# A change to a kernel

A Trainium2 kernel in raw Bass for eight cores. Each change is traced through the code before it is run; then its result is given, and at the end why.

## The inputs

From the reference program:

~~~python
D_MODEL = 1024
BATCH = 16
SEQ = 256
DEPTH = 1
DEC_BATCH = 8
DEC_SEQ = 2048
PAST_LEN = 512
GRID_W = 64
EPS = 1e-6
A_HEADS = 4
A_HEAD_DIM = 128
A_WIDTH = A_HEADS * A_HEAD_DIM
CHUNK = 128
MLA_HEADS = 4
QK_NOPE = 128
QK_ROPE = 64
V_HEAD = 128
B_WIDTH = MLA_HEADS * V_HEAD
Q_RANK = 256
KV_RANK = 128
AXIS_PAIRS = QK_ROPE // 4
ROPE_THETA = 10000.0
Q_BLOCK = 128
ATTN_SCALE = 1.0 / math.sqrt(QK_NOPE + QK_ROPE)
IN_WIDTHS = (A_WIDTH, A_WIDTH, A_WIDTH, Q_RANK, KV_RANK, QK_ROPE, B_WIDTH)
IN_WIDTH = 3 * A_WIDTH + Q_RANK + KV_RANK + QK_ROPE + B_WIDTH
MIX_WIDTH = A_WIDTH + B_WIDTH
def setup_inputs(seed: int = 0) -> dict:
    key = jax.random.key(seed)
    ks = jax.random.split(key, 20)
    def nrm(k, shape, scale=1.0):
        return jax.random.normal(k, shape, jnp.float32) * scale
    return {
        'x_prompt': nrm(ks[0], (BATCH, SEQ, D_MODEL)),
        'x_sample': nrm(ks[1], (DEC_BATCH, DEC_SEQ, D_MODEL)),
        'cache_ckv': nrm(ks[2], (DEC_BATCH, DEPTH, PAST_LEN, KV_RANK)),
        'cache_krope': nrm(ks[3], (DEC_BATCH, DEPTH, PAST_LEN, QK_ROPE)),
        'c': nrm(ks[4], (DEC_BATCH, D_MODEL)),
        'c_ctx': nrm(ks[5], (D_MODEL,)),
        'norm_g': 1.0 + nrm(ks[6], (DEPTH, D_MODEL), 0.02),
        'w_ada': nrm(ks[7], (DEPTH, D_MODEL, 3 * D_MODEL), D_MODEL ** -0.5),
        'b_ada': nrm(ks[8], (DEPTH, 3 * D_MODEL), 0.01),
        'w_in': nrm(ks[9], (DEPTH, D_MODEL, IN_WIDTH), D_MODEL ** -0.5),
        'w_s': nrm(ks[10], (DEPTH, A_HEADS, CHUNK, CHUNK), CHUNK ** -0.5),
        'b_s': nrm(ks[11], (DEPTH, A_HEADS, CHUNK), 0.02),
        'g_v': 1.0 + nrm(ks[12], (DEPTH, A_HEADS, A_HEAD_DIM), 0.02),
        'q_norm_g': 1.0 + nrm(ks[13], (DEPTH, Q_RANK), 0.02),
        'w_uq': nrm(ks[14], (DEPTH, Q_RANK, MLA_HEADS * (QK_NOPE + QK_ROPE)), Q_RANK ** -0.5),
        'kv_norm_g': 1.0 + nrm(ks[15], (DEPTH, KV_RANK), 0.02),
        'w_ukv': nrm(ks[16], (DEPTH, KV_RANK, MLA_HEADS * (QK_NOPE + V_HEAD)), KV_RANK ** -0.5),
        'w_o': nrm(ks[17], (DEPTH, MIX_WIDTH, D_MODEL), MIX_WIDTH ** -0.5),
        'final_g': 1.0 + nrm(ks[18], (D_MODEL,), 0.02),
    }
~~~

## The kernel

This version passes the check below. Parts that the changes do not touch are left out, as marked.

~~~python
import contextlib
import math
import numpy as np
import concourse.bass as bass
import concourse.mybir as mybir
from concourse.bass_utils import run_bass_kernel_spmd
F32 = mybir.dt.float32
BF16 = mybir.dt.bfloat16
AF = mybir.ActivationFunctionType
ALU = mybir.AluOpType
AX = mybir.AxisListType
NCORES = 8
D = 1024
TS = 2048
TP = 256
PAST = 512
EPS = 1e-6
ATTN_SCALE = 1.0 / math.sqrt(192.0)
NKEY = TS + PAST
NG = 5
NB = 4
NCH = NKEY // 128
W_COLS = {"ck": (1536, 448), "v": (512, 512), "u": (0, 512), "ga": (1024, 512), "gb": (1984, 512)}
W_ORDER = ("v", "u", "ck", "ga", "gb")
def group_plan(g):
    nxt = g + 1 < NG
    if g == 0:
        out = [("v", 0, t) for t in range(4)] + [("u", 0, h) for h in range(4)] + [("wprep",)]
        out += [("ck", 0, t) for t in range(4)] + [("ckr", 0), ("vr", 0), ("xsq", 1, 0), ("xsq", 1, 1)]
        out += [("ga", 0, 0), ("ga", 0, 1), ("ga", 0, 2), ("ctq", 0), ("ga", 0, 3), ("ctk", 0), ("xsq", 1, 2),
                ("xsq", 1, 3), ("xrs", 1), ("qr", 0, 0), ("gb", 0, 0), ("q", 0, 0), ("gb", 0, 1), ("q", 0, 1),
                ("gb", 0, 2), ("qr", 0, 1), ("gb", 0, 3), ("mix", 0, 0), ("q", 0, 2), ("trk", 1, 0), ("mix", 0, 1),
                ("trk", 1, 1), ("q", 0, 3), ("mix", 0, 2), ("trk", 1, 2), ("mix", 0, 3), ("trk", 1, 3)]
        return out
    out = []
    if g == 1:
        out += [("ps", p, c, hh) for p in range(2) for c in range(2) for hh in range(2)]
    for t in range(4):
        out.append(("v", g, t))
        if g == 1 and t == 1:
            out += [("ppv", p, hh) for p in range(2) for hh in range(2)]
        if nxt and t > 0:
            out.append(("xsq", g + 1, t - 1))
    out.append(("ck", g, 0))
    if nxt:
        out += [("xsq", g + 1, 3), ("xrs", g + 1)]
    out += [("ck", g, 1), ("ck", g, 2), ("ck", g, 3), ("ckr", g), ("vr", g)]
    if g == 1:
        out += [("prs", p, hh) for p in range(2) for hh in range(2)]
    out += [("u", g, h) for h in range(4)]
    if g == 2:
        out.append(("cache",))
    out += [("ctq", g), ("ga", g, 0), ("ctk", g), ("ga", g, 1)]
    if g == 1:
        out += [("pvu", p, hh) for p in range(2) for hh in range(2)]
    out += [("q", g, 0), ("ga", g, 2), ("q", g, 1), ("ga", g, 3), ("qr", g, 0), ("gb", g, 0), ("q", g, 2),
            ("gb", g, 1), ("q", g, 3), ("trk", g + 1, 0), ("gb", g, 2), ("trk", g + 1, 1), ("qr", g, 1),
            ("gb", g, 3), ("mix", g, 0), ("trk", g + 1, 2), ("mix", g, 1), ("trk", g + 1, 3), ("mix", g, 2),
            ("mix", g, 3)]
    return [s for s in out if nxt or s[0] != "trk"]
PLAN_A = [("mod", kc) for kc in range(8)] + [("modx",)] + [("trk", 0, q) for q in range(4)]
# ... lines 62 to 67 left out
    def put(u, *steps):
        side.setdefault(u, []).extend(steps)
# ... lines 70 to 115 left out
PLAN_B = make_plan_b()
# ... lines 117 to 142 left out
TB = Tables()
def build_program():
    nc = bass.Bass("TRN2", target_bir_lowering=False)
    def din(name, shape):
        return nc.dram_tensor(name, list(shape), F32, kind="ExternalInput").ap()
    def dout(name, shape):
        return nc.dram_tensor(name, list(shape), F32, kind="ExternalOutput").ap()
# ... lines 150 to 156 left out
    w_sT_d, b_s_d, g_v_d = din("w_sT", [128, 512]), din("b_s", [1, 512]), din("g_v", [1, 512])
    qng_d = din("q_norm_gT", [128, 2])
    w_uqn_d, w_uqr_d = din("w_uqnT", [128, 1024]), din("w_uqr", [128, 512])
    kvg_d = din("kv_norm_g", [1, 128])
# ... lines 161 to 167 left out
    with contextlib.ExitStack() as st:
        def sb(name, shape, dt, stack=st):
            return stack.enter_context(nc.sbuf_tensor("s_" + name, list(shape), dt))
        def sem(name):
            return st.enter_context(nc.semaphore(name))
        QpT = sb("QpT", [128, NB * 2048], BF16)
        QrR = sb("QrR", [128, NB * 1024], BF16)
        QrU = sb("QrU", [128, NB * 1024], BF16)
        aout = sb("aout", [128, NB * 2048], BF16)
        sgb = sb("sgb", [128, NB * 2048], BF16)
        ckvT = sb("ckvT", [128, NKEY], BF16)
        ckv_tok = sb("ckv_tok", [128, NKEY], BF16)
        KrT = sb("KrT", [128, NKEY], BF16)
# ... lines 181 to 188 left out
        w_in = {k: sb("w_in_" + k, [128, 8 * W_COLS[k][1]], BF16, sa) for k in ("ck", "v", "u", "gb", "ga")}
        hT = [sb("hT%d" % i, [128, 8 * 512], BF16, sa) for i in range(2)]
# ... lines 191 to 203 left out
        g_v_bc = sb("g_v_bc", [128, 512], F32, sa)
        kvg_bc = sb("kvg_bc", [128, 128], F32, sa)
# ... lines 206 to 224 left out
        PT = [sb("PT%d" % i, [128, 1024], BF16, sv) for i in range(4)]
# ... lines 226 to 236 left out
        ada_st = [QpT[:, 0:4096].bitcast(F32), QpT[:, 4096:8192].bitcast(F32), QrR[:, :].bitcast(F32),
                  QrU[:, :].bitcast(F32), aout[:, 0:4096].bitcast(F32), aout[:, 4096:8192].bitcast(F32),
                  sgb[:, 0:4096].bitcast(F32), sgb[:, 4096:8192].bitcast(F32)]
        win_st = {"v": (ada_st[0], ada_st[1]), "u": (ada_st[2], ada_st[3]), "ck": (ada_st[4], ada_st[5]),
                  "ga": (ada_st[6], ada_st[7]), "gb": (ada_st[0], ada_st[1])}
        w_uqnT = ckvT[:, 0:1024]
        w_ukT = ckvT[:, 1024:1536]
        idf = rk[0]
        ropeA, ropeB = vt[2], vt[3]
        w_uqr = ckv_tok[:, 0:1024].bitcast(F32)
# ... lines 247 to 256 left out
        psA = [st.enter_context(nc.psum_tensor("p_A%d" % i, [128, 1024], F32)) for i in range(2)]
        psO = st.enter_context(nc.psum_tensor("p_O", [128, 1024], F32))
        psM = st.enter_context(nc.psum_tensor("p_M", [128, 1024], F32))
# ... lines 260 to 263 left out
        d_cv, d_small, d_csk, d_gv, d_kvg, d_uqr = (sem("d_cv"), sem("d_small"), sem("d_csk"), sem("d_gv"),
                                                    sem("d_kvg"), sem("d_uqr"))
# ... lines 266 to 268 left out
        d_win = {k: (sem("d_win_%s0" % k), sem("d_win_%s1" % k)) for k in W_ORDER}
# ... lines 270 to 278 left out
        e_ada, F_full, T_full, M_full, S_full, e_pv = (sem("e_ada"), sem("F_full"), sem("T_full"), sem("M_full"),
                                                       sem("S_full"), sem("e_pv"))
# ... lines 281 to 283 left out
        a_self, a_sc, a_cast, a_rx, a_ckq, a_rck, a_rv, a_prinv = (
            sem("a_self"), sem("a_sc"), sem("a_cast"), sem("a_rx"), sem("a_ckq"), sem("a_rck"), sem("a_rv"),
            sem("a_prinv"))
        a_exp, a_oc, a_rinv, a_ry = sem("a_exp"), sem("a_oc"), sem("a_rinv"), sem("a_ry")
        a_ysq = sem("a_ysq")
        v_self, v_const, v_mod, v_cast, v_xn, v_cqn, v_cko, v_rk, v_vs, v_vn, v_rope, v_pacc = (
            sem("v_self"), sem("v_const"), sem("v_mod"), sem("v_cast"), sem("v_xn"), sem("v_cqn"), sem("v_cko"),
            sem("v_rk"), sem("v_vs"), sem("v_vn"), sem("v_rope"), sem("v_pacc"))
# ... lines 292 to 299 left out
        def fbank(name):
            return banks[TB.F[name] % 6]
        def ffull(name):
            return TB.F[name]
        def fdone(name):
            return F_done[TB.F[name] % 6], TB.F[name] // 6 + 1
        def tdone(name):
            return T_done[TB.T[name] % 2], TB.T[name] // 2 + 1
        def tfull(name):
            return TB.T[name] + 1
        def mfull(name):
            return TB.M[name] + 1
        def mdone(name):
            return TB.M[name] + 1
        def x_tile(n):
            if n < 6:
                return xplace[n % 2]
            return xfar[n % 2] if n < 8 else xplace[n % 4]
        def x_landed(n):
            if n < 6:
                return d_x[n % 2], 16 * (n // 2 + 1)
            if n < 8:
                return d_xfar[n % 2], 16
            return d_x[n % 4], 16 * ((n - 4) // 4 + (3 if n % 4 < 2 else 0))
        def tok0(g, t):
            return (1536 if g == 0 else (g - 1) * 512) + t * 128
        def blk(g):
            return 3 if g == 0 else g - 1
        RX_N = {s: n + 1 for n, s in enumerate([s for s in PLAN_A if s[0] in ("xst", "xrs")])}
        ROPE_N = {}
        for _s in PLAN_A:
            if _s[0] == "qr" and _s[1] > 0:
                ROPE_N[_s] = len(ROPE_N)
        PS_N = {s: n for n, s in enumerate([s for s in PLAN_A if s[0] == "ps"])}
        def tensor_program(pe):
            def open_f(name):
                k = TB.F[name]
                if k >= 6:
                    pe.wait_ge(F_done[k % 6], k // 6)
                return banks[k % 6]
            def open_t(name):
                k = TB.T[name]
                if k >= 2:
                    pe.wait_ge(T_done[k % 2], k // 2)
                return tbank[k % 2]
            def open_m(name):
                k = TB.M[name]
                if k >= 2:
                    pe.wait_ge(M_done, k - 1)
                return mbank[k % 2]
            def need_w(key, g):
                if g == 0:
                    i = W_ORDER.index(key)
                    pe.wait_ge(v_cast, i + 1)
                    pe.wait_ge(a_cast, i + 1)
            def feature_major(step, key):
                _, g, h = step
                need_w(key, g)
                bank = open_f(step)
                for kc in range(8):
                    ins = pe.matmul(bank, lhsT=w_in[key][:, kc * 512 + h * 128:kc * 512 + (h + 1) * 128],
                                    rhs=hT[g % 2][:, kc * 512:(kc + 1) * 512], start=(kc == 0), stop=(kc == 7))
                ins.then_inc(F_full, 1)
            def token_major(step, key, n):
                _, g, t = step
                need_w(key, g)
                bank = open_f(step)
                for kc in range(8):
                    ins = pe.matmul(bank[:, 0:n], lhsT=hT[g % 2][:, kc * 512 + t * 128:kc * 512 + (t + 1) * 128],
                                    rhs=w_in[key][:, kc * n:(kc + 1) * n], start=(kc == 0), stop=(kc == 7))
                ins.then_inc(F_full, 1)
            for step in PLAN_A:
# ... lines 372 to 413 left out
                elif kind == "v":
                    g = step[1]
                    if step[2] == 0:
                        for q in range(4):
                            pe.wait_ge(*tdone(("trk", g, q)))
                    token_major(step, "v", 512)
                elif kind == "ck":
                    token_major(step, "ck", 448)
                elif kind in ("u", "ga", "gb"):
                    feature_major(step, kind)
                elif kind == "ctq":
# ... lines 425 to 441 left out
                elif kind == "q":
                    _, g, h = step
                    bank = open_f(step)
                    pe.wait_ge(*tdone(("ctq", g)))
                    for k2 in range(2):
                        ins = pe.matmul(bank, lhsT=w_qp[:, k2 * 512 + h * 128:k2 * 512 + (h + 1) * 128],
                                        rhs=cqnT[:, k2 * 512:(k2 + 1) * 512], start=(k2 == 0), stop=(k2 == 1))
# ... lines 449 to 473 left out
                        ins = pe.matmul(bank[:, h * 128:(h + 1) * 128], lhsT=vn[t][:, h * 128:(h + 1) * 128],
                                        rhs=w_sT[:, h * 128:(h + 1) * 128], start=False, stop=(h == 3))
                    ins.then_inc(F_full, 1)
                elif kind == "ps":
                    _, p, c, hh = step
                    bank = open_f(step)
                    if PS_N[step] == 0:
                        pe.wait_ge(*tdone(("ctk", 0)))
                        for h in range(4):
                            pe.wait_ge(*fdone(("q", 0, h)))
                        pe.wait_ge(*fdone(("qr", 0, 0)))
                        pe.wait_ge(*fdone(("qr", 0, 1)))
                    h = 2 * p + hh
                    for s in range(2):
                        k0 = tok0(0, 2 * s + c)
                        q0 = 3 * 2048 + h * 512 + s * 256
                        r0 = 3 * 1024 + p * 512 + s * 256
                        pe.matmul(bank[:, s * 256:(s + 1) * 256], lhsT=ckvT[:, k0:k0 + 128], rhs=QpT[:, q0:q0 + 256],
                                  start=True, stop=False)
                        ins = pe.matmul(bank[:, s * 256:(s + 1) * 256], lhsT=KrT[hh * 64:hh * 64 + 64, k0:k0 + 128],
                                        rhs=QrU[hh * 64:hh * 64 + 64, r0:r0 + 256], start=False, stop=True)
                    ins.then_inc(F_full, 1)
                elif kind == "ppv":
                    _, p, hh = step
                    bank = open_f(step)
                    pe.wait_ge(*fdone(("ps", p, 0, hh)))
                    pe.wait_ge(*fdone(("ps", p, 1, hh)))
                    for s in range(2):
                        for c in range(2):
# ... lines 503 to 552 left out
            for step in PLAN_B:
# ... lines 554 to 557 left out
                elif kind == "unit":
                    U = step[1]
# ... lines 560 to 623 left out
        def scalar_program(act):
            own = [0]
            def chained(ins):
                own[0] += 1
                ins.then_inc(a_self, 1)
                act.wait_ge(a_self, own[0])
            def rstd(c0, n, done, scale=1.0):
                chained(act.activation(out=ss[:, c0:c0 + n], in_=ss[:, c0:c0 + n], func=AF.Ln, bias=EPS,
                                   scale=scale))
                act.activation(out=rst[:, c0:c0 + n], in_=ss[:, c0:c0 + n], func=AF.Exp, scale=-0.5).then_inc(done, 1)
            act.wait_ge(d_cv, 16)
            act.activation(out=sc_f[:], in_=cv_f[:], func=AF.Silu).then_inc(a_sc, 1)
            def cast(key):
                i = W_ORDER.index(key)
                n = W_COLS[key][1]
                act.wait_ge(d_win[key][1], 16)
                act.activation(out=w_in[key][:, 4 * n:8 * n], in_=win_st[key][1][:, 0:4 * n],
                               func=AF.Copy).then_inc(a_cast, 1)
            for step in PLAN_A:
                kind = step[0]
# ... lines 644 to 679 left out
                elif kind == "v":
                    _, g, t = step
                    if g == 0 and t == 0:
                        cast("v")
                    if g == 0 and t == 3:
                        cast("u")
                    act.wait_ge(F_full, ffull(step))
                    if g > 0:
# ... lines 688 to 701 left out
                elif kind == "ck":
                    _, g, t = step
                    n = 4 * g + t
                    bank = fbank(step)
                    if g == 0 and t == 2:
                        cast("ga")
                    act.wait_ge(F_full, ffull(step))
                    if g > 0:
                        act.wait_ge(T_full, tfull(("ctq", g - 1)))
                    act.activation(out=cqn[t][:, 0:256], in_=bank[:, 0:256], func=AF.Square, scale=1.0 / 16.0,
                                   accum_out=ss[:, 20 + 2 * n:21 + 2 * n])
# ... lines 713 to 723 left out
                elif kind == "ga":
                    _, g, h = step
                    act.wait_ge(F_full, ffull(step))
                    if 4 * g + h >= 2:
                        act.wait_ge(v_tg, 4 * g + h - 1)
                    act.activation(out=sga[h % 2][:, :], in_=fbank(step), func=AF.Silu).then_inc(fdone(step)[0], 1)
                    if g == 0 and h == 1:
                        cast("gb")
                elif kind == "gb":
                    _, g, h = step
                    act.wait_ge(F_full, ffull(step))
                    if g == 0:
                        dst = p_sgb[:, h * 512:(h + 1) * 512]
                    else:
                        dst = sgb[:, blk(g) * 2048 + h * 512:blk(g) * 2048 + (h + 1) * 512]
                        act.wait_ge(v_cast, 5)
                        if g >= 2:
                            act.wait_ge(*fdone(("pvu", 1, 1)))
                        if g == 4:
                            act.wait_ge(v_xn, 20)
                    act.activation(out=dst, in_=fbank(step), func=AF.Silu).then_inc(fdone(step)[0], 1)
                elif kind == "ctq":
                    g = step[1]
                    act.wait_ge(T_full, tfull(("ctq", g)))
                    if g > 0:
                        act.wait_ge(F_full, ffull(("q", g - 1, 3)))
                    if g > 1:
                        act.wait_ge(F_full, ffull(("qs", g - 1, 1)))
                    act.activation(out=cqnT[:, :], in_=tbank[TB.T[("ctq", g)] % 2], func=AF.Copy).then_inc(
                        tdone(("ctq", g))[0], 1)
                elif kind == "q" and step[2] % 2 == 0:
                    _, g, h = step
                    act.wait_ge(F_full, ffull(step))
                    if g == 0:
                        act.wait_ge(v_cast, 5)
                    if g >= 2:
                        act.wait_ge(*fdone(("pvu", 1, 1)))
                    o = blk(g) * 2048 + h * 512
                    act.activation(out=QpT[:, o:o + 512], in_=fbank(step), func=AF.Copy).then_inc(fdone(step)[0], 1)
                elif kind == "qr" and step[1] > 0:
                    _, g, p = step
# ... lines 765 to 788 left out
            for step in PLAN_B:
                kind = step[0]
                if kind == "unit":
                    U = step[1]
# ... lines 793 to 827 left out
        def vector_program(dve):
            own = [0]
            def chained(ins):
                own[0] += 1
                ins.then_inc(v_self, 1)
                dve.wait_ge(v_self, own[0])
            dve.memset(ones_f[:], 1.0)
            dve.memset(ones_b[:], 1.0)
            dve.wait_ge(p_id, 1)
            dve.tensor_copy(out=ident_b[:], in_=idf[:, :]).then_inc(v_const, 1)
            def cast(key):
                n = W_COLS[key][1]
                dve.wait_ge(d_win[key][0], 16)
                dve.tensor_copy(out=w_in[key][:, 0:4 * n], in_=win_st[key][0][:, 0:4 * n]).then_inc(v_cast, 1)
            for step in PLAN_A:
                kind = step[0]
                if kind == "xst":
# ... lines 845 to 854 left out
                        n = 4 * g + t
                        dve.tensor_scalar_mul(out=xn[t][:], in0=x_tile(n),
                                              scalar1=rst[:, n:n + 1]).then_inc(v_xn, 1)
                elif kind == "mod":
                    kc = step[1]
                    if kc == 0:
                        dve.wait_ge(a_sc, 1)
                        dve.tensor_copy(out=sc_b[:], in_=sc_f[:]).then_inc(v_scf, 1)
                    dve.wait_ge(d_ada[kc], 16)
                    if kc >= 2:
                        dve.wait_ge(e_ada, kc - 1)
                    dve.tensor_copy(out=ada_b[kc % 2][:, 0:1024], in_=ada_st[kc][:, 0:1024]).then_inc(v_mc, 1)
                elif kind == "modx":
                    step = ("mod",)
# ... lines 869 to 922 left out
                elif kind == "v":
# ... lines 924 to 929 left out
                    dve.tensor_reduce(out=ss[:, 60 + 4 * n:64 + 4 * n],
                                      in_=sga[t % 2][:, :].rearrange("p (h d) -> p h d", d=128), op=ALU.add,
                                      axis=AX.X).then_inc(v_vs, 1)
                    if g == 0 and t == 3:
                        cast("ck")
                elif kind == "ckr":
                    g = step[1]
                    if g == 0:
                        cast("ga")
                    if g == 1:
                        dve.wait_ge(v_wqr, 1)
                    dve.wait_ge(a_rck, g + 1)
                    if g == 0:
                        dve.wait_ge(d_kvg, 16)
                    if g == 4:
                        dve.wait_ge(*fdone(("pvu", 1, 1)))
# ... lines 946 to 994 left out
                elif kind == "vr":
                    g = step[1]
                    dve.wait_ge(a_rv, g + 1)
                    for t in range(4):
                        n = 4 * g + t
                        dve.wait_ge(p_vg, n + 1)
                        if g > 0:
                            dve.wait_ge(F_full, ffull(("mix", g - 1, t)))
                        r = rst[:, 60 + 4 * n:64 + 4 * n].unsqueeze(2).broadcast_to([128, 4, 128])
                        dve.tensor_tensor(out=vn[t][:, :].rearrange("p (h d) -> p h d", d=128),
                                          in0=vt[t][:, :].rearrange("p (h d) -> p h d", d=128), in1=r,
                                          op=ALU.mult).then_inc(v_vn, 1)
                    if g == 0:
                        cast("gb")
                elif kind == "ctk":
                    g = step[1]
                    name = step
                    tb = tbank[TB.T[name] % 2]
                    dve.wait_ge(T_full, tfull(name))
                    if g == 1:
                        dve.wait_ge(F_full, ffull(("wprep", 1)))
                    k0 = tok0(g, 0)
                    dve.tensor_copy(out=ckvT[:, k0:k0 + 512], in_=tb[:, 0:512])
# ... lines 1018 to 1029 left out
                elif kind == "q" and step[2] % 2 == 1:
                    _, g, h = step
                    dve.wait_ge(F_full, ffull(step))
                    if g == 0:
                        dve.wait_ge(a_cast, 5)
                    if g >= 2:
                        dve.wait_ge(*fdone(("pvu", 1, 1)))
                    o = blk(g) * 2048 + h * 512
                    dve.tensor_copy(out=QpT[:, o:o + 512], in_=fbank(step)).then_inc(fdone(step)[0], 1)
                elif kind == "qr":
                    _, g, p = step
                    r0 = blk(g) * 1024 + p * 512
                    dve.wait_ge(F_full, ffull(step))
                    if g == 0:
                        dve.wait_ge(a_cast, 5)
                        dve.tensor_copy(out=QrU[:, r0:r0 + 512], in_=fbank(step)).then_inc(fdone(step)[0], 1)
                    else:
                        dve.wait_ge(v_vn, 4 * g + 4)
# ... lines 1048 to 1067 left out
                elif kind == "mix":
# ... lines 1069 to 1073 left out
                    else:
                        dst = aout[:, blk(g) * 2048:(blk(g) + 1) * 2048]
                        if g == 1:
                            dve.wait_ge(a_cast, 5)
                        if g == 2:
                            dve.wait_ge(F_full, ffull(("prs", 1, 1)))
                        if g == 4:
# ... lines 1081 to 1085 left out
                elif kind == "ppv":
                    _, p, hh = step
                    dve.wait_ge(*fdone(("ps", p, 0, hh)))
                    dve.wait_ge(*fdone(("ps", p, 1, hh)))
                    dve.wait_ge(a_cast, 5)
                    dve.tensor_tensor(out=pacc[2 * p + hh], in0=pPT[PS_N[("ps", p, 0, hh)]],
                                      in1=pPT[PS_N[("ps", p, 1, hh)]], op=ALU.add).then_inc(v_pacc, 1)
                elif kind == "pvu":
                    _, p, hh = step
# ... lines 1095 to 1102 left out
            for step in PLAN_B:
                kind = step[0]
                if kind == "unit":
                    U = step[1]
# ... lines 1107 to 1178 left out
        def gpsimd_program(pool):
# ... lines 1180 to 1190 left out
            for step in PLAN_A:
# ... lines 1192 to 1212 left out
                elif kind == "ckr":
                    g = step[1]
                    if g == 0:
                        pool.dma_start(out=csk[:, :], in_=csk_d).then_inc(d_csk, 16)
                        for i in (1, 2):
                            pool.dma_start(out=csq[i % 2][:, :],
                                           in_=csq_d[:, (i - 1) * 1024:i * 1024]).then_inc(d_csq[i % 2], 16)
# ... lines 1220 to 1247 left out
        def sync_program(sp):
            def load_x(n):
                if n in (6, 7):
                    sp.wait_ge(v_cast, 2)
                    sp.wait_ge(a_cast, 2)
                elif 2 <= n < 6:
                    sp.wait_ge(v_xn, n - 1)
                elif n in (10, 11):
                    sp.wait_ge(v_cast, 5)
                    sp.wait_ge(a_cast, 5)
                elif n >= 8:
                    sp.wait_ge(v_xn, n - 3)
                src = xp_d[n * 128:(n + 1) * 128, :] if n < 4 else xs_d[(n - 4) * 128:(n - 3) * 128, :]
                sp.dma_start(out=x_tile(n), in_=src).then_inc(x_landed(n)[0], 16)
            def load_ada(kc):
                sp.dma_start(out=ada_st[kc], in_=w_ada_d[kc * 128:(kc + 1) * 128, 0:2048]).then_inc(d_ada[kc], 16)
            def load_w(key):
                n = W_COLS[key][1]
                for i in range(2):
                    sp.dma_start(out=win_st[key][i][:, 0:4 * n],
                                 in_=w_in_d[key][:, i * 4 * n:(i + 1) * 4 * n]).then_inc(d_win[key][i], 16)
# ... lines 1269 to 1279 left out
            sp.dma_start(out=b_adaT[:], in_=b_adaT_d).then_inc(d_small, 16)
            sp.dma_start(out=norm_gT[:], in_=norm_gT_d).then_inc(d_small, 16)
            sp.dma_start(out=qng[:], in_=qng_d).then_inc(d_small, 16)
            sp.dma_start(out=w_uqr, in_=w_uqr_d).then_inc(d_uqr, 16)
            sp.wait_ge(e_ada, 2)
            load_w("v")
            sp.dma_start(out=g_v_bc[:], in_=g_v_d.partition_broadcast(128)).then_inc(d_gv, 16)
            sp.dma_start(out=kvg_bc[:], in_=kvg_d.partition_broadcast(128)).then_inc(d_kvg, 16)
            sp.wait_ge(e_ada, 4)
            load_w("u")
            sp.dma_start(out=w_uqn_st, in_=w_uqn_d).then_inc(d_uqn, 16)
            sp.dma_start(out=w_uk_st, in_=w_ukT_d).then_inc(d_uk, 16)
            sp.wait_ge(e_ada, 6)
            load_w("ck")
            sp.wait_ge(e_ada, 8)
            load_w("ga")
            load_x(4)
            load_x(5)
            sp.wait_ge(v_cast, 1)
            sp.wait_ge(a_cast, 1)
            load_w("gb")
            load_x(6)
            load_x(7)
            for step in PLAN_A:
                kind = step[0]
                if kind == "v" and step[2] == 0 and 0 < step[1] < NG - 1:
                    for t in range(4):
                        load_x(4 * (step[1] + 1) + t)
                elif kind == "ckr" and step[1] == 0:
                    for t in range(4):
                        sp.wait_ge(*fdone(("ck", 0, t)))
                        sp.dma_start(out=nckv_d[t * 128:(t + 1) * 128, :],
                                     in_=cko[:, t * 192:t * 192 + 128]).then_inc(d_ck, 16)
# ... lines 1313 to 1318 left out
            def load_xres(r):
                src = xp_d[r * 128:(r + 1) * 128, :] if r < 4 else xs_d[(r - 4) * 128:(r - 3) * 128, :]
                if 3 <= r < 7:
                    sp.wait_ge(v_py, 2 * (r - 3) + 2)
                elif r >= 7:
                    sp.wait_ge(M_done, mdone(("op", (r - 3) // 4, (r - 3) % 4, 1)))
                sp.dma_start(out=xres[r % 3][:], in_=src).then_inc(d_xr[r % 3], 16)
            for r in range(3):
                load_xres(r)
            def load_wo(k):
                if k >= 2:
                    sp.wait_ge(v_wog, k - 1)
                sp.dma_start(out=wo_st[k % 2][:, :], in_=w_o_d[k * 128:(k + 1) * 128, :]).then_inc(d_wos[k % 2], 16)
# ... lines 1332 to 1365 left out
_NC_CACHE = {}
def kernel(x_prompt, x_sample, cache_ckv, cache_krope, c, c_ctx, norm_g, w_ada, b_ada,
# ... lines 1368 to 1413 left out
    R = res.results
# ... lines 1415 to 1423 left out
~~~

## The check

Each version is built for the chip and then run in the instruction-level simulator with its race detector on. The run must end, and the outputs must be finite and agree with the reference within bounds. A version can fail by a data race, a semaphore race, a deadlock, NaN or inf, wrong values, a read of memory that it has not written, or a refusal by the build. The simulator fills memory that was never written with NaN and refuses most reads of bytes that still belong to an earlier tile.

## Change 1, to the kernel above

~~~diff
--- before.py
+++ after.py
@@ -22,19 +22,19 @@
 NCH = NKEY // 128
 W_COLS = {"ck": (1536, 448), "v": (512, 512), "u": (0, 512), "ga": (1024, 512), "gb": (1984, 512)}
 W_ORDER = ("v", "u", "ck", "ga", "gb")
+CAST_V = (("v", 0), ("u", 0), ("ck", 0), ("ga", 0), ("ga", 1), ("gb", 0))
+CAST_A = (("v", 1), ("u", 1), ("ck", 1), ("gb", 1))
 def group_plan(g):
     nxt = g + 1 < NG
     if g == 0:
-        out = [("v", 0, t) for t in range(4)] + [("u", 0, h) for h in range(4)] + [("wprep",)]
-        out += [("ck", 0, t) for t in range(4)] + [("ckr", 0), ("vr", 0), ("xsq", 1, 0), ("xsq", 1, 1)]
-        out += [("ga", 0, 0), ("ga", 0, 1), ("ga", 0, 2), ("ctq", 0), ("ga", 0, 3), ("ctk", 0), ("xsq", 1, 2),
-                ("xsq", 1, 3), ("xrs", 1), ("qr", 0, 0), ("gb", 0, 0), ("q", 0, 0), ("gb", 0, 1), ("q", 0, 1),
-                ("gb", 0, 2), ("qr", 0, 1), ("gb", 0, 3), ("mix", 0, 0), ("q", 0, 2), ("trk", 1, 0), ("mix", 0, 1),
-                ("trk", 1, 1), ("q", 0, 3), ("mix", 0, 2), ("trk", 1, 2), ("mix", 0, 3), ("trk", 1, 3)]
+        out = [("v", 0, t) for t in range(4)] + [("u", 0, h) for h in range(4)] + [("ck", 0, t) for t in range(4)]
+        out += [("ckr", 0), ("vr", 0)] + [("ga", 0, h) for h in range(4)] + [("wprep",), ("ctq", 0), ("ctk", 0)]
+        out += [("q", 0, 0), ("q", 0, 1), ("qr", 0, 0), ("q", 0, 2), ("q", 0, 3), ("qr", 0, 1)]
+        out += [("mix", 0, t) for t in range(4)] + [("xsq", 1, t) for t in range(4)] + [("xrs", 1)]
+        out += [("ps", p, c, hh) for p in range(2) for c in range(2) for hh in range(2)]
+        out += [("trk", 1, q) for q in range(4)] + [("gb", 0, h) for h in range(4)]
         return out
     out = []
-    if g == 1:
-        out += [("ps", p, c, hh) for p in range(2) for c in range(2) for hh in range(2)]
     for t in range(4):
         out.append(("v", g, t))
         if g == 1 and t == 1:
@@ -238,7 +238,7 @@
                   QrU[:, :].bitcast(F32), aout[:, 0:4096].bitcast(F32), aout[:, 4096:8192].bitcast(F32),
                   sgb[:, 0:4096].bitcast(F32), sgb[:, 4096:8192].bitcast(F32)]
         win_st = {"v": (ada_st[0], ada_st[1]), "u": (ada_st[2], ada_st[3]), "ck": (ada_st[4], ada_st[5]),
-                  "ga": (ada_st[6], ada_st[7]), "gb": (ada_st[0], ada_st[1])}
+                  "ga": (ada_st[6], ada_st[7]), "gb": (ada_st[4], ada_st[5])}
         w_uqnT = ckvT[:, 0:1024]
         w_ukT = ckvT[:, 1024:1536]
         idf = rk[0]
@@ -325,6 +325,10 @@
             return (1536 if g == 0 else (g - 1) * 512) + t * 128
         def blk(g):
             return 3 if g == 0 else g - 1
+        def cast_done(key, half):
+            if (key, half) in CAST_V:
+                return v_cast, CAST_V.index((key, half)) + 1
+            return a_cast, CAST_A.index((key, half)) + 1
         RX_N = {s: n + 1 for n, s in enumerate([s for s in PLAN_A if s[0] in ("xst", "xrs")])}
         ROPE_N = {}
         for _s in PLAN_A:
@@ -349,9 +353,24 @@
                 return mbank[k % 2]
             def need_w(key, g):
                 if g == 0:
-                    i = W_ORDER.index(key)
-                    pe.wait_ge(v_cast, i + 1)
-                    pe.wait_ge(a_cast, i + 1)
+                    pe.wait_ge(*cast_done(key, 0))
+                    pe.wait_ge(*cast_done(key, 1))
+            def first_group(key, n):
+                bank = [open_f((key, 0, i)) for i in range(4)]
+                for half in range(2):
+                    pe.wait_ge(*cast_done(key, half))
+                    for i in range(4):
+                        for kc in range(4 * half, 4 * half + 4):
+                            w = w_in[key][:, kc * n:(kc + 1) * n]
+                            h = hT[0][:, kc * 512:(kc + 1) * 512]
+                            if key == "u":
+                                ins = pe.matmul(bank[i], lhsT=w[:, i * 128:(i + 1) * 128], rhs=h, start=(kc == 0),
+                                                stop=(kc == 7))
+                            else:
+                                ins = pe.matmul(bank[i][:, 0:n], lhsT=h[:, i * 128:(i + 1) * 128], rhs=w,
+                                                start=(kc == 0), stop=(kc == 7))
+                        if half == 1:
+                            ins.then_inc(F_full, 1)
             def feature_major(step, key):
                 _, g, h = step
                 need_w(key, g)
@@ -416,9 +435,18 @@
                     if step[2] == 0:
                         for q in range(4):
                             pe.wait_ge(*tdone(("trk", g, q)))
-                    token_major(step, "v", 512)
+                    if g > 0:
+                        token_major(step, "v", 512)
+                    elif step[2] == 0:
+                        first_group("v", 512)
                 elif kind == "ck":
-                    token_major(step, "ck", 448)
+                    if step[1] > 0:
+                        token_major(step, "ck", 448)
+                    elif step[2] == 0:
+                        first_group("ck", 448)
+                elif kind == "u" and step[1] == 0:
+                    if step[2] == 0:
+                        first_group("u", 512)
                 elif kind in ("u", "ga", "gb"):
                     feature_major(step, kind)
                 elif kind == "ctq":
@@ -442,6 +470,9 @@
                 elif kind == "q":
                     _, g, h = step
                     bank = open_f(step)
+                    if g == 0 and h == 0:
+                        pe.wait_ge(*fdone(("wprep", 0)))
+                        pe.wait_ge(*fdone(("wprep", 1)))
                     pe.wait_ge(*tdone(("ctq", g)))
                     for k2 in range(2):
                         ins = pe.matmul(bank, lhsT=w_qp[:, k2 * 512 + h * 128:k2 * 512 + (h + 1) * 128],
@@ -474,25 +505,30 @@
                         ins = pe.matmul(bank[:, h * 128:(h + 1) * 128], lhsT=vn[t][:, h * 128:(h + 1) * 128],
                                         rhs=w_sT[:, h * 128:(h + 1) * 128], start=False, stop=(h == 3))
                     ins.then_inc(F_full, 1)
-                elif kind == "ps":
-                    _, p, c, hh = step
-                    bank = open_f(step)
+                elif kind == "ps" and step[3] == 0:
+                    _, p, c, _ = step
+                    bank = [open_f(("ps", p, c, hh)) for hh in range(2)]
                     if PS_N[step] == 0:
                         pe.wait_ge(*tdone(("ctk", 0)))
                         for h in range(4):
                             pe.wait_ge(*fdone(("q", 0, h)))
                         pe.wait_ge(*fdone(("qr", 0, 0)))
                         pe.wait_ge(*fdone(("qr", 0, 1)))
-                    h = 2 * p + hh
+                    for hh in range(2):
+                        for s in range(2):
+                            k0, q0 = tok0(0, 2 * s + c), 3 * 2048 + (2 * p + hh) * 512 + s * 256
+                            pe.matmul(bank[hh][:, s * 256:(s + 1) * 256], lhsT=ckvT[:, k0:k0 + 128],
+                                      rhs=QpT[:, q0:q0 + 256], start=(s == 0), stop=False,
+                                      skip_group_check=True)
                     for s in range(2):
-                        k0 = tok0(0, 2 * s + c)
-                        q0 = 3 * 2048 + h * 512 + s * 256
-                        r0 = 3 * 1024 + p * 512 + s * 256
-                        pe.matmul(bank[:, s * 256:(s + 1) * 256], lhsT=ckvT[:, k0:k0 + 128], rhs=QpT[:, q0:q0 + 256],
-                                  start=True, stop=False)
-                        ins = pe.matmul(bank[:, s * 256:(s + 1) * 256], lhsT=KrT[hh * 64:hh * 64 + 64, k0:k0 + 128],
-                                        rhs=QrU[hh * 64:hh * 64 + 64, r0:r0 + 256], start=False, stop=True)
-                    ins.then_inc(F_full, 1)
+                        k0, r0 = tok0(0, 2 * s + c), 3 * 1024 + p * 512 + s * 256
+                        for hh in range(2):
+                            ins = pe.matmul(bank[hh][:, s * 256:(s + 1) * 256],
+                                            lhsT=KrT[hh * 64:hh * 64 + 64, k0:k0 + 128],
+                                            rhs=QrU[hh * 64:hh * 64 + 64, r0:r0 + 256], start=False, stop=(s == 1),
+                                            skip_group_check=True)
+                            if s == 1:
+                                ins.then_inc(F_full, 1)
                 elif kind == "ppv":
                     _, p, hh = step
                     bank = open_f(step)
@@ -634,7 +670,6 @@
             act.wait_ge(d_cv, 16)
             act.activation(out=sc_f[:], in_=cv_f[:], func=AF.Silu).then_inc(a_sc, 1)
             def cast(key):
-                i = W_ORDER.index(key)
                 n = W_COLS[key][1]
                 act.wait_ge(d_win[key][1], 16)
                 act.activation(out=w_in[key][:, 4 * n:8 * n], in_=win_st[key][1][:, 0:4 * n],
@@ -681,7 +716,7 @@
                     _, g, t = step
                     if g == 0 and t == 0:
                         cast("v")
-                    if g == 0 and t == 3:
+                    if g == 0 and t == 2:
                         cast("u")
                     act.wait_ge(F_full, ffull(step))
                     if g > 0:
@@ -703,8 +738,6 @@
                     _, g, t = step
                     n = 4 * g + t
                     bank = fbank(step)
-                    if g == 0 and t == 2:
-                        cast("ga")
                     act.wait_ge(F_full, ffull(step))
                     if g > 0:
                         act.wait_ge(T_full, tfull(("ctq", g - 1)))
@@ -727,16 +760,16 @@
                     if 4 * g + h >= 2:
                         act.wait_ge(v_tg, 4 * g + h - 1)
                     act.activation(out=sga[h % 2][:, :], in_=fbank(step), func=AF.Silu).then_inc(fdone(step)[0], 1)
-                    if g == 0 and h == 1:
-                        cast("gb")
                 elif kind == "gb":
                     _, g, h = step
+                    if g == 0 and h == 0:
+                        cast("gb")
                     act.wait_ge(F_full, ffull(step))
                     if g == 0:
                         dst = p_sgb[:, h * 512:(h + 1) * 512]
                     else:
                         dst = sgb[:, blk(g) * 2048 + h * 512:blk(g) * 2048 + (h + 1) * 512]
-                        act.wait_ge(v_cast, 5)
+                        act.wait_ge(*cast_done("gb", 0))
                         if g >= 2:
                             act.wait_ge(*fdone(("pvu", 1, 1)))
                         if g == 4:
@@ -755,7 +788,7 @@
                     _, g, h = step
                     act.wait_ge(F_full, ffull(step))
                     if g == 0:
-                        act.wait_ge(v_cast, 5)
+                        act.wait_ge(*cast_done("v", 0))
                     if g >= 2:
                         act.wait_ge(*fdone(("pvu", 1, 1)))
                     o = blk(g) * 2048 + h * 512
@@ -835,10 +868,11 @@
             dve.memset(ones_b[:], 1.0)
             dve.wait_ge(p_id, 1)
             dve.tensor_copy(out=ident_b[:], in_=idf[:, :]).then_inc(v_const, 1)
-            def cast(key):
+            def cast(key, half=0):
                 n = W_COLS[key][1]
-                dve.wait_ge(d_win[key][0], 16)
-                dve.tensor_copy(out=w_in[key][:, 0:4 * n], in_=win_st[key][0][:, 0:4 * n]).then_inc(v_cast, 1)
+                dve.wait_ge(d_win[key][half], 16)
+                dve.tensor_copy(out=w_in[key][:, half * 4 * n:(half + 1) * 4 * n],
+                                in_=win_st[key][half][:, 0:4 * n]).then_inc(v_cast, 1)
             for step in PLAN_A:
                 kind = step[0]
                 if kind == "xst":
@@ -855,6 +889,8 @@
                         n = 4 * g + t
                         dve.tensor_scalar_mul(out=xn[t][:], in0=x_tile(n),
                                               scalar1=rst[:, n:n + 1]).then_inc(v_xn, 1)
+                    if g == 1:
+                        cast("gb")
                 elif kind == "mod":
                     kc = step[1]
                     if kc == 0:
@@ -930,12 +966,13 @@
                     dve.tensor_reduce(out=ss[:, 60 + 4 * n:64 + 4 * n],
                                       in_=sga[t % 2][:, :].rearrange("p (h d) -> p h d", d=128), op=ALU.add,
                                       axis=AX.X).then_inc(v_vs, 1)
+                    if g == 0 and t == 0:
+                        cast("ck")
                     if g == 0 and t == 3:
-                        cast("ck")
+                        cast("ga")
+                        cast("ga", 1)
                 elif kind == "ckr":
                     g = step[1]
-                    if g == 0:
-                        cast("ga")
                     if g == 1:
                         dve.wait_ge(v_wqr, 1)
                     dve.wait_ge(a_rck, g + 1)
@@ -1004,8 +1041,6 @@
                         dve.tensor_tensor(out=vn[t][:, :].rearrange("p (h d) -> p h d", d=128),
                                           in0=vt[t][:, :].rearrange("p (h d) -> p h d", d=128), in1=r,
                                           op=ALU.mult).then_inc(v_vn, 1)
-                    if g == 0:
-                        cast("gb")
                 elif kind == "ctk":
                     g = step[1]
                     name = step
@@ -1031,7 +1066,7 @@
                     _, g, h = step
                     dve.wait_ge(F_full, ffull(step))
                     if g == 0:
-                        dve.wait_ge(a_cast, 5)
+                        dve.wait_ge(*cast_done("v", 1))
                     if g >= 2:
                         dve.wait_ge(*fdone(("pvu", 1, 1)))
                     o = blk(g) * 2048 + h * 512
@@ -1041,7 +1076,7 @@
                     r0 = blk(g) * 1024 + p * 512
                     dve.wait_ge(F_full, ffull(step))
                     if g == 0:
-                        dve.wait_ge(a_cast, 5)
+                        dve.wait_ge(*cast_done("u", 1))
                         dve.tensor_copy(out=QrU[:, r0:r0 + 512], in_=fbank(step)).then_inc(fdone(step)[0], 1)
                     else:
                         dve.wait_ge(v_vn, 4 * g + 4)
@@ -1074,7 +1109,7 @@
                     else:
                         dst = aout[:, blk(g) * 2048:(blk(g) + 1) * 2048]
                         if g == 1:
-                            dve.wait_ge(a_cast, 5)
+                            dve.wait_ge(*cast_done("gb", 1))
                         if g == 2:
                             dve.wait_ge(F_full, ffull(("prs", 1, 1)))
                         if g == 4:
@@ -1087,7 +1122,7 @@
                     _, p, hh = step
                     dve.wait_ge(*fdone(("ps", p, 0, hh)))
                     dve.wait_ge(*fdone(("ps", p, 1, hh)))
-                    dve.wait_ge(a_cast, 5)
+                    dve.wait_ge(*cast_done("gb", 1))
                     dve.tensor_tensor(out=pacc[2 * p + hh], in0=pPT[PS_N[("ps", p, 0, hh)]],
                                       in1=pPT[PS_N[("ps", p, 1, hh)]], op=ALU.add).then_inc(v_pacc, 1)
                 elif kind == "pvu":
@@ -1213,6 +1248,7 @@
                 elif kind == "ckr":
                     g = step[1]
                     if g == 0:
+                        pool.wait_ge(d_win["gb"][0], 16)
                         pool.dma_start(out=csk[:, :], in_=csk_d).then_inc(d_csk, 16)
                         for i in (1, 2):
                             pool.dma_start(out=csq[i % 2][:, :],
@@ -1253,8 +1289,8 @@
                 elif 2 <= n < 6:
                     sp.wait_ge(v_xn, n - 1)
                 elif n in (10, 11):
-                    sp.wait_ge(v_cast, 5)
-                    sp.wait_ge(a_cast, 5)
+                    sp.wait_ge(*cast_done("gb", 0))
+                    sp.wait_ge(*cast_done("gb", 1))
                 elif n >= 8:
                     sp.wait_ge(v_xn, n - 3)
                 src = xp_d[n * 128:(n + 1) * 128, :] if n < 4 else xs_d[(n - 4) * 128:(n - 3) * 128, :]
@@ -1280,26 +1316,26 @@
             sp.dma_start(out=b_adaT[:], in_=b_adaT_d).then_inc(d_small, 16)
             sp.dma_start(out=norm_gT[:], in_=norm_gT_d).then_inc(d_small, 16)
             sp.dma_start(out=qng[:], in_=qng_d).then_inc(d_small, 16)
-            sp.dma_start(out=w_uqr, in_=w_uqr_d).then_inc(d_uqr, 16)
             sp.wait_ge(e_ada, 2)
             load_w("v")
-            sp.dma_start(out=g_v_bc[:], in_=g_v_d.partition_broadcast(128)).then_inc(d_gv, 16)
-            sp.dma_start(out=kvg_bc[:], in_=kvg_d.partition_broadcast(128)).then_inc(d_kvg, 16)
             sp.wait_ge(e_ada, 4)
             load_w("u")
+            sp.dma_start(out=g_v_bc[:], in_=g_v_d.partition_broadcast(128)).then_inc(d_gv, 16)
+            sp.wait_ge(e_ada, 6)
+            load_w("ck")
+            sp.dma_start(out=kvg_bc[:], in_=kvg_d.partition_broadcast(128)).then_inc(d_kvg, 16)
+            sp.wait_ge(e_ada, 8)
+            load_w("ga")
             sp.dma_start(out=w_uqn_st, in_=w_uqn_d).then_inc(d_uqn, 16)
             sp.dma_start(out=w_uk_st, in_=w_ukT_d).then_inc(d_uk, 16)
-            sp.wait_ge(e_ada, 6)
-            load_w("ck")
-            sp.wait_ge(e_ada, 8)
-            load_w("ga")
+            sp.dma_start(out=w_uqr, in_=w_uqr_d).then_inc(d_uqr, 16)
             load_x(4)
             load_x(5)
-            sp.wait_ge(v_cast, 1)
-            sp.wait_ge(a_cast, 1)
-            load_w("gb")
             load_x(6)
             load_x(7)
+            sp.wait_ge(*cast_done("ck", 0))
+            sp.wait_ge(*cast_done("ck", 1))
+            load_w("gb")
             for step in PLAN_A:
                 kind = step[0]
                 if kind == "v" and step[2] == 0 and 0 < step[1] < NG - 1:
~~~

### Trace

1. The diff in order.
 - `CAST_V`/`CAST_A`: six casts on the vector engine, four on the scalar engine. `v_cast` and `a_cast` change meaning.
 - Group 0 plan: `wprep` moves after `ga`; `q`, `qr`, `mix` come before `xsq`/`xrs` of group 1; `ps` moves in; `gb` is last.
 - `win_st["gb"]` moves from QpT to aout.
 - PE: `first_group` for v, u, ck over four banks; a wprep wait in `q`; paired `ps`.
 - Scalar: u cast at t 2, ga cast gone, gb cast at `gb` 0 0. Vector: ck at t 0, both ga halves at t 3, gb in `xrs` 1.
 - Waits on 5 become `cast_done`. Pool waits on `d_win["gb"][0]`. SP reorders its loads.

2. Do the new indices match the order of the casts? On the vector engine ck0 is at v t 0, ga0 and ga1 at v t 3, gb0 in `xrs` 1, which gives 3, 4, 5, 6, provided v and u are cast before v t 0; those calls are in left-out lines. On the scalar engine v is at t 0, u at t 2 and gb at `gb` 0 0; the ck call is left out and has to lie between u and gb. The table wants 1, 2, 3, 4. `load_x(6)` still waits for 2 and 2, which still means v and u. Every printed wait on 5 was replaced, including those in `mix`, `ppv` and x 10/11.

3. Staging reuse. `gb` now lands in `ada_st[4]`, `ada_st[5]`, the ck staging. `sp.wait_ge(*cast_done("ck", 0))` and its partner are waits for `v_cast` 3 and `a_cast` 3 before `load_w("gb")`, so both readers have finished. The earlier ada rows there were freed by `e_ada` 6 before ck was loaded.

4. Who writes over live staging?
 - `q` 0 writes QpT at 3*2048 = 6144 up to 8192, inside `ada_st[1]`, read by the scalar cast of v1. Odd heads on the vector engine wait `a_cast` 1. Even heads are on the scalar engine, whose `F_full` waits follow PE's wait for `a_cast` 1 in `first_group`.
 - `qr` 0 writes QrU at 3072 to 4096, `ada_st[3]`, read by the u1 cast; `cast_done("u", 1)` is `a_cast` 2.
 - `gb` 1 writes sgb, where ga was staged. The wait `v_cast` 6 lies past 4 and 5.
 - `mix` 1 writes aout block 0, gb0 staging. That cast is earlier on the vector engine, and the wait is `a_cast` 4.
 - x 10 and 11 wait `v_cast` 6 and `a_cast` 4, so all casts are done whatever `xplace[2]` and `xplace[3]` alias.

5. Do x tiles 6 and 7 survive? They sit in `xfar`, whose definition is left out. Their load waits for both u casts, which suggests QrR/QrU. Formerly `xrs` 1 preceded `qr` 0 0; now `qr` 0 writes QrU columns 3072 to 4096 before `xsq` 1 reads these tiles. A tile of 1024 float32 takes 2048 bf16 columns, so it fits outside that range. Nothing printed shows an overlap, and this point stays open.

6. Slots of `first_group`. `ffull` returns the index itself, without +1. Does that wait one too few? The step `("mod",)` may hold index 0 without an increment on `F_full`; then v is 1 to 4, u 5 to 8, ck 9 to 12, and v t 0 waits for 1, which its own last matmul gives. Numbering v from 0 would not fit the passing code. For u the opens need `F_done` for mod, v0 and v1. The scalar engine handles v0 and v1 before its u cast at t 2. That cast precedes the F_full wait for t 2. There is no cycle. For ck the opens need v2, v3, v4-th slot and u evacuations, none of which needs ck results.

7. Values in `first_group`: half 0 runs kc 0 to 3 with start at kc 0, half 1 runs kc 4 to 7 with stop at kc 7. Four groups are open at once, but in four distinct banks of six, so no first flag clears another's bits. The u operand is `kc*512 + i*128`, as in `feature_major`; v and ck use n = 512 and 448 as before. The `F_full` increments come in order i = 0 to 3, each on that group's last matmul.

8. The paired `ps`. The plan order is p, c, hh, so names hh 0 and 1 are adjacent and opens follow the plan. In one bank s = 0 starts, which by the Trainium skill's PSUM page clears the bits of the whole 2 KiB bank; s = 1 with `start=False` then finds clear bits on columns 256 to 511 and overwrites. The KrT products come afterwards and add to both halves. Formerly the second start cleared bits after the first half was complete, so the sums are the same. Could two row tiles write one bank? hh 0 uses partitions 0-63 and only bank[0]; hh 1 uses 64-127 and only bank[1]. The skill's warning about row tiles in one bank does not apply. Increment order is hh 0, then hh 1.

9. `wprep` later. Its staging `w_uqnT`, `w_ukT` fills ckvT 0 to 1536; `ctk` 0 writes 1536 to 2048, and `tok0` gives 1536 for group 0, so nothing overlaps. `ctk` 1 keeps its wait for `wprep` 1. `q` 0 0 now waits for both wprep evacuations, so `w_qp` is written first. The place of `w_uqn_st` and `w_uk_st` is left out; wprep still precedes `trk` 1 and the gb casts. `w_uqr` in ckv_tok 0 to 1024 is disjoint from group 0's tokens, and `ckr` 1 keeps the `v_wqr` wait. Who casts it is left out.

10. Cycles through SP and Pool. SP: x 4 and 5 wait `v_xn` 3 and 4, from group 0's scaling; x 6, 7 wait casts 2; then ck casts; then gb. None needs anything later on SP. Pool at `ckr` waits for gb0's load, which needs only the ck casts. The vector engine at `ckr`/`vr` may wait on Pool, but ck0 was cast at v t 0. ga casts at v t 3 need `e_ada` 8 only. `xrs` 1 casts gb0 after that load; PE's `gb` comes later. The scalar gb cast precedes its `F_full` wait. No cycle appears.

11. Prompt buffers. `ps` now fills `pPT` before the gb casts, and `mix` 0 writes its prompt output then too. If either aliased aout, live gb staging would be lost; both definitions are left out. Releases on `pvu` guard QpT, sgb and ckv_tok, which points to those buffers. `pacc` is guarded by `cast_done("gb", 1)`, which fits aout, and `ppv` runs in group 1. In QpT and sgb the v and ga casts are done: the scalar engine took `v_cast` 1 at `q` 0 0, and ga's matmuls waited for 4 and 5.

12. Weighing. No certain fault follows from the printed lines. The riskiest new access is gb staging in aout, closed by the two `cast_done("ck", …)` waits and the `cast_done("gb", 1)` waits. What remains open is hidden aliasing of `xfar`, `p_aout` and the wprep staging, whose failure would be a race. The forecast is a pass.

Verdict before the run: it passes the check (chance of passing: 70 in 100).

### Result

The version passed the check. It also gave the right result on a Trainium2 chip.

## Why change 1 passed

A near version read memory that it had not written, or went out of bounds:

~~~text
RuntimeError: Attempt to read data for sbuf tensor s_w_qp (id: 57) accessed memory that's uninitialized
~~~

From that version to this one:

~~~diff
--- before.py
+++ after.py
@@ -471,4 +471,7 @@
                     _, g, h = step
                     bank = open_f(step)
+                    if g == 0 and h == 0:
+                        pe.wait_ge(*fdone(("wprep", 0)))
+                        pe.wait_ge(*fdone(("wprep", 1)))
                     pe.wait_ge(*tdone(("ctq", g)))
                     for k2 in range(2):
@@ -516,5 +519,6 @@
                             k0, q0 = tok0(0, 2 * s + c), 3 * 2048 + (2 * p + hh) * 512 + s * 256
                             pe.matmul(bank[hh][:, s * 256:(s + 1) * 256], lhsT=ckvT[:, k0:k0 + 128],
-                                      rhs=QpT[:, q0:q0 + 256], start=True, stop=False)
+                                      rhs=QpT[:, q0:q0 + 256], start=(s == 0), stop=False,
+                                      skip_group_check=True)
                     for s in range(2):
                         k0, r0 = tok0(0, 2 * s + c), 3 * 1024 + p * 512 + s * 256
@@ -522,5 +526,6 @@
                             ins = pe.matmul(bank[hh][:, s * 256:(s + 1) * 256],
                                             lhsT=KrT[hh * 64:hh * 64 + 64, k0:k0 + 128],
-                                            rhs=QrU[hh * 64:hh * 64 + 64, r0:r0 + 256], start=False, stop=True)
+                                            rhs=QrU[hh * 64:hh * 64 + 64, r0:r0 + 256], start=False, stop=(s == 1),
+                                            skip_group_check=True)
                             if s == 1:
                                 ins.then_inc(F_full, 1)
~~~

The place most likely to break is `q` of group 0 reading `w_qp`. In the old plan `wprep` came before the four `ck` and `ga` 0, 1. With six F banks, `ga` 0 and `ga` 1 reused its two slots, so `open_f` had already waited for both evacuations before any `q`.

The new plan puts `wprep` straight before `ctq`, `ctk` and `q` 0 0. That `q` open waits for the slot six places back, not for `wprep`, and `tdone(("ctq", g))` covers only `cqnT`.

What keeps it right is `pe.wait_ge(*fdone(("wprep", 0)))` and the line for `("wprep", 1)`. The near version lacks both, and its message names the tensor: `s_w_qp` read while uninitialized. The one printed read of `w_qp` is `lhsT=w_qp[...]` in the `q` step, which `q` 0 0 runs first. The `ps` lines, which also differ, do not touch `w_qp`: there the second `start=True` would have cleared the first half's written bits before the KrT products were added, a separate fault that this message does not report.

The rule comes from the code: a bank reuse had served as an unstated wait, and the reorder removed it. The message confirms that without the two waits `w_qp` was read before it was written; the part played by the bank reuse is counted from the two plans.

The trace in hindsight. The forecast was right. Step 9 decided it, though it did not say that slot reuse had protected `w_qp` before; step 12 ranked gb staging above it.

- Step 6, "v2, v3, v4-th slot": the `ck` opens need v 2, v 3, u 0 and u 1.
- Step 10, "which needs only the ck casts": SP also passes `v_xn` 3 and 4 and both casts at 2 first.
- Step 11, "before the gb casts": gb0 is cast at `xrs` 1, ahead of `ps` in the plan; only gb1 follows it.

Steps 2, 5, 9 and 11 leaned on left-out lines. The passing run and the right chip result show no harm from `xfar`, prompt buffers or wprep staging.

To carry over. When a plan reorder moves a producer close to its reader, check whether the reader had been ordered only by a later bank reuse. If so, count the slots between them and look for an explicit wait.
